# A change to a kernel

A Trainium2 kernel in raw Bass. Each change is traced through the code before it is run; then its result is given, and at the end why.

## The inputs

From the reference program:

~~~python
D_MODEL = 1024
BATCH = 1
SEQ = 1024
DEPTH = 1
DEC_BATCH = 1
DEC_SEQ = 64
PAST_LEN = 512
CHUNK = 64
EPS = 1e-6
GLA_HEADS = 4
GLA_DK = 64
GLA_DV = 128
GLA_RANK = 16
GLA_TAU = 16.0
FOX_HEADS = 8
FOX_DH = 64
MEM_HEADS = 4
MEM_DH = 128
N_MEM = 256
N_BRANCH = 3
BRANCH_W = 512
Q_BLOCK = 128
PEER_HEADS = 8
N_KEYS = 128
N_EXPERTS = N_KEYS * N_KEYS
PEER_TOPK = 16
PEER_DKEY = 256
PEER_DHALF = PEER_DKEY // 2
PEER_TOK_BLOCK = 128
IN_SIZES = (GLA_HEADS * GLA_DK, GLA_HEADS * GLA_DK, GLA_HEADS * GLA_DV, GLA_HEADS * GLA_DV, GLA_RANK,
            FOX_HEADS * FOX_DH, FOX_HEADS * FOX_DH, FOX_HEADS * FOX_DH, FOX_HEADS,
            MEM_HEADS * MEM_DH, N_BRANCH * D_MODEL)
IN_TOTAL = sum(IN_SIZES)
kernel_name = "hybrid_gla_fox_mem_peer_stream_step"
~~~

The reference program's inputs, by name, type and shape:

~~~text
x_prompt: float32 [1, 1024, 1024]
x_sample: float32 [1, 64, 1024]
mem_prompt: float32 [1, 256, 1024]
cache_fox_k: float32 [1, 1, 512, 8, 64]
cache_fox_v: float32 [1, 1, 512, 8, 64]
cache_fox_logf: float32 [1, 1, 512, 8]
state_gla: float32 [1, 1, 4, 64, 128]
cache_mem_k: float32 [1, 1, 256, 4, 128]
cache_mem_v: float32 [1, 1, 256, 4, 128]
g_attn: float32 [1, 1024]
w_in: float32 [1, 1024, 6680]
gla_w_a2: float32 [1, 16, 256]
gla_b_a: float32 [1, 256]
gla_g_out: float32 [1, 128]
fox_b_f: float32 [1, 8]
fox_g_q: float32 [1, 64]
fox_g_k: float32 [1, 64]
mem_g_q: float32 [1, 128]
mem_g_in: float32 [1, 1024]
mem_w_kv: float32 [1, 1024, 1024]
mem_g_k: float32 [1, 128]
w_branch: float32 [1, 3, 512, 1024]
w_out: float32 [1, 1024, 1024]
g_ffn: float32 [1, 1024]
peer_w_q: float32 [1, 1024, 2048]
peer_sub_keys: float32 [1, 8, 2, 128, 128]
peer_u: float32 [1, 16384, 1024]
peer_v: float32 [1, 16384, 1024]
~~~

## The kernel

This version passes the check below. Parts that the changes do not touch are left out, as marked.

~~~python
import concourse.bass as bass
from concourse import mybir
from contextlib import ExitStack
F32 = mybir.dt.float32
U32 = mybir.dt.uint32
I32 = mybir.dt.int32
ALU = mybir.AluOpType
ACT = mybir.ActivationFunctionType
AX = mybir.AxisListType
D = 1024
DT = D // 128
SEQ, SAMPLE_T, PAST = 1024, 64, 512
TOKENS = SEQ + SAMPLE_T
TILES = SEQ // 128
# ... lines 15 to 19 left out
FH, FD = 8, 64
MH, MD, NMEM = 4, 128, 256
MT = NMEM // 128
BW = 512
# ... lines 24 to 29 left out
def rows(tile, T):
    if isinstance(tile, int):
        return slice(tile * 128, tile * 128 + T)
    return bass.ds(tile * 128, T)
# ... lines 34 to 38 left out
    def sb(self, name, shape, dt=F32):
        return self.ctx.enter_context(self.nc.sbuf_tensor(f"{self.tag}_{name}", shape, dt))
    def pb(self, name, shape, dt=F32):
        return self.ctx.enter_context(self.nc.psum_tensor(f"{self.tag}_{name}", shape, dt))
    def sem(self, name):
        self.sems.append(self.ctx.enter_context(self.nc.semaphore(f"{self.tag}_{name}")))
        return self.sems[-1]
# ... lines 46 to 52 left out
def constants(nc, c):
    with nc.Block() as block:
        s = c.sem("const")
        @block.gpsimd
        def _(pool):
            n = [0]
            def step(ins):
# ... lines 60 to 84 left out
def input_projection(nc, c, x_all, g_attn, w_in1, proj, hT_spill):
    UN = 18
    RING = 6
    with ExitStack() as ctx:
        m = Scope(nc, ctx, "in")
        g_bc = m.sb("g_bc", [128, D])
        x_tile = [m.sb(f"x_tile{k}", [128, D]) for k in range(2)]
# ... lines 92 to 100 left out
        s_x = m.sem("s_x")
        s_w = [m.sem(f"s_w{k}") for k in range(2)]
        s_sq, s_std, s_rstd, s_h, s_tr, s_hT = (m.sem(n) for n in ("s_sq", "s_std", "s_rstd", "s_h", "s_tr", "s_hT"))
# ... lines 104 to 107 left out
        with nc.Block() as block:
            @block.sync
            def _(sp):
                sp.dma_start(g_bc[:, :], g_attn[0:1, :].broadcast_to([128, D])).then_inc(s_g, 16)
                def load(tile, T):
                    sp.dma_start(x_tile[0][:T, :], x_all[rows(tile, T), :]).then_inc(s_x, 16)
# ... lines 114 to 116 left out
                with sp.Fori(1, TILES) as t:
                    sp.wait_ge(s_h, t)
                    load(t, 128)
                sp.wait_ge(s_h, TILES)
# ... lines 121 to 123 left out
                def store_chunks(b, load_more):
                    for u in range(UN):
# ... lines 126 to 128 left out
                        sp.dma_start(proj[tile * 128:tile * 128 + T, bass.ds(chunk * PW, PW)],
                                     out[:T, u % RING, :]).then_inc(s_put[u % RING], 16)
# ... lines 131 to 141 left out
            def _(pe):
                def transposes(tile, T):
                    pe.wait_ge(s_h, tile + 1)
# ... lines 145 to 168 left out
            def evacuate(eng, parity, copy):
                eng.sem_inc(s_ev[parity], 3)
                with eng.Fori(0, P_CHUNKS // 2) as b:
                    for u in range(parity, UN, 2):
                        T = 128 if u % 9 < TILES else SAMPLE_T
                        eng.wait_ge(s_mm, b * UN + u + 1)
                        eng.wait_ge(s_put[u % RING], 16 * (b * 3 + u // RING + 1))
                        copy(out[:T, u % RING, :], p_mm[u % RING][:T, :PW]).then_inc(s_ev[parity], 1)
            @block.scalar
            def _(act):
                def stats(tile, T):
                    act.wait_ge(s_x, 16 * (tile + 1))
                    nc.scalar.activation(squares[:T, :], x_tile[0][:T, :], ACT.Square,
                                         accum_out=stat[:T, 0:1]).then_inc(s_sq, 1)
                    act.wait_ge(s_sq, tile + 1)
                    nc.scalar.activation(stat[:T, 1:2], stat[:T, 0:1], ACT.Sqrt, bias=c.eps[:T, :],
                                         scale=1.0 / D).then_inc(s_std, 1)
                    act.wait_ge(s_tr, tile + 1)
                    nc.scalar.copy(hT[:, :, bass.ds(tile * 128, T)],
                                   p_tr[:, :].rearrange("p (a b) -> p a b", b=128)[:, :, :T]).then_inc(s_hT, 1)
# ... lines 189 to 195 left out
            def _(dve):
                dve.wait_ge(s_g, 16)
                def norm(tile, T):
                    dve.wait_ge(s_std, tile + 1)
                    nc.vector.reciprocal(stat[:T, 2:3], stat[:T, 1:2]).then_inc(s_rstd, 1)
# ... lines 201 to 203 left out
                    nc.vector.scalar_tensor_tensor(out=h_tile[:T, :], in0=x_tile[0][:T, :], scalar=stat[:T, 2:3],
                                                   in1=g_bc[:T, :], op0=ALU.mult, op1=ALU.mult).then_inc(s_h, 1)
# ... lines 206 to 213 left out
def memory_projection(nc, c, mem, g_in, w_kv, g_k, mem_k, mem_v):
    with ExitStack() as ctx:
# ... lines 216 to 230 left out
        s_g, s_w, s_x, s_sq, s_std, s_h, s_tr, s_hT = (m.sem(n) for n in (
# ... lines 232 to 234 left out
        with nc.Block() as block:
            @block.sync
            def _(sp):
                sp.dma_start(x[:, :, :], mem.rearrange("(a p) d -> p a d", p=128)).then_inc(s_x, 16)
                sp.dma_start(g_bc[:, :], g_in[0:1, :].broadcast_to([128, D])).then_inc(s_g, 16)
                sp.dma_start(gk_bc[:, :], g_k[0:1, :].broadcast_to([128, MD])).then_inc(s_g, 16)
# ... lines 241 to 247 left out
            def _(pe):
                for a in range(MT):
                    pe.wait_ge(s_h, a + 1)
# ... lines 251 to 265 left out
            def _(act):
                act.wait_ge(s_x, 16)
                for a in range(MT):
                    if a:
                        act.wait_ge(s_sq, a)
                    nc.scalar.activation(squares[:, :], x[:, a, :], ACT.Square,
                                         accum_out=stat[:, a, 0:1]).then_inc(s_sq, 1)
                for a in range(MT):
                    act.wait_ge(s_sq, a + 1)
                    nc.scalar.activation(stat[:, a, 1:2], stat[:, a, 0:1], ACT.Sqrt, bias=c.eps[:, :],
                                         scale=1.0 / D).then_inc(s_std, 1)
# ... lines 277 to 280 left out
                for a in range(MT):
# ... lines 282 to 285 left out
                    nc.scalar.activation(kst[:, a, MH:2 * MH], kst[:, a, 0:MH], ACT.Sqrt, bias=c.eps[:, :],
                                         scale=1.0 / MD).then_inc(s_kstd, 1)
            @block.vector
            def _(dve):
                n = [0]
                def link(ins):
                    n[0] += 1
                    ins.then_inc(s_d, 1)
                    dve.wait_ge(s_d, n[0])
                dve.wait_ge(s_g, 32)
                for a in range(MT):
                    dve.wait_ge(s_std, a + 1)
                    link(nc.vector.reciprocal(stat[:, a, 2:3], stat[:, a, 1:2]))
                    nc.vector.scalar_tensor_tensor(out=h[:, a, :], in0=x[:, a, :], scalar=stat[:, a, 2:3],
                                                   in1=g_bc[:, :], op0=ALU.mult, op1=ALU.mult).then_inc(s_h, 1)
                for a in range(MT):
                    dve.wait_ge(s_ksq, a + 1)
                    nc.vector.tensor_reduce(out=kst[:, a, 0:MH], in_=ksq[:, a, :].rearrange("p (h d) -> p h d", h=MH),
                                            axis=AX.X, op=ALU.add).then_inc(s_kss, 1)
# ... lines 305 to 310 left out
                    nc.vector.tensor_tensor(out=k3, in0=k3, in1=gk_bc[:, :].unsqueeze(1).broadcast_to([128, MH, MD]),
                                            op=ALU.mult).then_inc(s_kn, 1)
        m.retire()
def mixers(nc, c, proj, small, caches, mem_k, mem_v, outs, oT_spill):
# ... lines 315 to 319 left out
    with ExitStack() as ctx:
# ... lines 321 to 351 left out
        S = [m.sb(f"S{k}", [GDK, GH, GDV]) for k in range(2)]
# ... lines 353 to 363 left out
        diag = m.sb("diag", [128, FH, 128])
# ... lines 365 to 368 left out
        PP = m.sb("PP", [128, FH, 128])
# ... lines 370 to 377 left out
        p_y = m.pb("p_y", [128, BW])
# ... lines 379 to 403 left out
        with nc.Block() as block:
            @block.sync
            def _(sp):
                for dst, src, n in ((wa2[:, :], w_a2[0], None), (ba_bc[:, :], b_a, 256), (go_bc[:, :], g_out, GDV),
                                    (bf_bc[:, :], b_f, FH), (gq_bc[:, :], g_q, FD), (gk_bc[:, :], g_k, FD),
                                    (gm_bc[:, :], g_mq, MD)):
                    sp.dma_start(dst, src if n is None else src[0:1, :].broadcast_to([128, n])).then_inc(s["par"], 16)
                def load_P(t, T):
                    if not at0(t):
                        sp.wait_ge(s["ogl"], t)
                    sp.dma_start(P[:T, :], proj[rows(t, T), :]).then_inc(s["P"], 16)
# ... lines 415 to 457 left out
                for u in range(PAST_TILES):
# ... lines 459 to 463 left out
                    sp.dma_start(k_aug[:, :, 0:FD], h3(ck[rows(u, 128), :], FH)).then_inc(s["ck"], 16)
                    sp.dma_start(ls[:, 256:264], clf[rows(u, 128), :]).then_inc(s["ck"], 16)
# ... lines 466 to 485 left out
            def _(pe):
# ... lines 487 to 521 left out
                def values(t, n, half, slot, T, Tk):
                    b = pv_base(t)
                    pe.wait_ge(s_pts[half], b + n + 2)
                    alone()
                    for h in range(HH):
                        hh = half * HH + h
                        if isinstance(slot, int):
                            v = V[:Tk, slot, hh * FD:(hh + 1) * FD]
                        else:
                            v = V[:Tk, bass.ds(slot, 1), hh * FD:(hh + 1) * FD].squeeze(1)
                        mm = nc.tensor.matmul(p_of[:T, hh * FD:(hh + 1) * FD], PT[:Tk, hh, :T], v,
                                              start=False, stop=True, skip_group_check=True)
                    mm.then_inc(s_pv[half], 1)
                def scores(t, n, half, k0, T, Tk):
                    pe.wait_ge(s_free[half], qk_base(t) + n + 1)
                    alone()
                    for h in range(HH):
                        hh = half * HH + h
                        mm = nc.tensor.matmul(p_h[half][:T, h, :Tk], qT[:, hh, :T], kT[:, hh, bass.ds(k0, Tk)],
                                              start=True, stop=True)
                    mm.then_inc(s_qk[half], 1)
                def tile(t, T, prior, gla_chunks):
# ... lines 544 to 590 left out
                    for h in range(GH):
# ... lines 592 to 594 left out
                        for ch in range(gla_chunks):
                            r = slice(ch * CHUNK, (ch + 1) * CHUNK)
                            mm = nc.tensor.matmul(o[r, :], qkdT[:, h, r], S[ch][:, h, :], start=False, stop=True,
                                                  skip_group_check=True)
# ... lines 599 to 680 left out
            def _(act):
                def tile(t, T, prior, gla_chunks):
                    u = key_step(t)
                    n = [0]
                    def link(ins):
                        n[0] += 1
                        ins.then_inc(s["a"], 1)
                        act.wait_ge(s["a"], n[0])
                    act.wait_ge(s["P"], 16 * (t + 1))
                    act.sem_inc(s["astep"], 1)
                    act.sem_clear(s["a"])
# ... lines 692 to 694 left out
                    nc.scalar.copy(gaT[:, :T], p_y[:GRANK, :T]).then_inc(s["gaT"], 1)
# ... lines 696 to 703 left out
                    nc.scalar.activation(sig[:T, :], P[:T, GG:GG + BW], ACT.Exp, scale=-1.0).then_inc(s["sig"], 1)
# ... lines 705 to 709 left out
                    nc.scalar.activation(ebl[:, :], p_y[:GDK, 16:24], ACT.Exp).then_inc(s["eb"], 1)
# ... lines 711 to 725 left out
                    for h in range(MH):
                        last = nc.scalar.activation(pm[:T, h, :], p_tr[:T, h * NMEM:(h + 1) * NMEM], ACT.Exp,
                                                    bias=mstat[:T, h:h + 1], accum_out=mstat[:T, MH + h:MH + h + 1])
                    last.then_inc(s["pm"], 1)
# ... lines 730 to 732 left out
                    def exps(n, k, half, src, Tk):
# ... lines 734 to 736 left out
                        for h in range(HH):
                            hh = half * HH + h
                            last = nc.scalar.activation(PP[:T, hh, :Tk], src[h], ACT.Exp, bias=fmax[:T, 2, hh:hh + 1],
                                                        accum_out=rsum[:T, hh:hh + 1])
                        last.then_inc(s_p[half], 1)
# ... lines 742 to 772 left out
            def _(dve):
# ... lines 774 to 780 left out
                def tile(t, T, prior, gla_chunks):
                    u = key_step(t)
                    n = [0]
                    def link(ins):
                        n[0] += 1
                        ins.then_inc(s["d"], 1)
                        dve.wait_ge(s["d"], n[0])
# ... lines 788 to 791 left out
                    dve.sem_clear(s["d"])
# ... lines 793 to 826 left out
                    nc.vector.tensor_scalar(out=la[:T, :], in0=ls[:T, 0:256], scalar1=1.0 / GLA_TAU, scalar2=None,
                                            op0=ALU.mult).then_inc(s["la"], 1)
# ... lines 829 to 846 left out
                    for h in range(GH):
                        last = nc.vector.copy_predicated(attT[:T, h, :T], c.upto_chunk[:T, :T].bitcast(I32),
                                                         p_g[:T, h * 128:h * 128 + T])
                    last.then_inc(s["att"], 1)
# ... lines 851 to 857 left out
                    for h in range(GH):
                        last = nc.vector.scalar_tensor_tensor(
                            out=S[1][:, h, :], in0=S[0][:, h, :], scalar=ebl[:, 2 * h:2 * h + 1],
                            in1=p_x[:GDK, h * GDV:(h + 1) * GDV], op0=ALU.mult, op1=ALU.add)
                    last.then_inc(s["S1"], 1)
# ... lines 863 to 865 left out
                    if gla_chunks == 2:
# ... lines 867 to 869 left out
                        for h in range(GH):
                            last = nc.vector.scalar_tensor_tensor(
                                out=S[0][:, h, :], in0=S[1][:, h, :], scalar=ebl[:, 2 * h + 1:2 * h + 2],
                                in1=p_y[:GDK, h * GDV:(h + 1) * GDV], op0=ALU.mult, op1=ALU.add)
                        last.then_inc(s["S2"], 1)
# ... lines 875 to 877 left out
                    nc.vector.tensor_tensor(out=h3(tmp[:T, :], GH), in0=h3(p_g[:T, :], GH), in1=bc(48, GH, GDV),
                                            op=ALU.mult).then_inc(s["og"], 1)
# ... lines 880 to 898 left out
                    nc.vector.tensor_tensor(out=h3(o_all[:T, 2 * BW:3 * BW], MH), in0=h3(p_g[:T, :], MH),
                                            in1=mstat[:T, 2 * MH:3 * MH].unsqueeze(2).broadcast_to([T, MH, MD]),
                                            op=ALU.mult).then_inc(s["omem"], 1)
                    for half in range(2):
                        hs = slice(half * HH, half * HH + HH)
                        dve.wait_ge(s_qk[half], qk_base(t) + 1)
                        nc.vector.tensor_tensor(out=diag[:T, hs, :T], in0=p_h[half][:T, :, :T],
                                                in1=c.future[:T, :T].unsqueeze(1).broadcast_to([T, HH, T]),
                                                op=ALU.add).then_inc(s["dg"], 1)
# ... lines 908 to 911 left out
                    if not (isinstance(prior, int) and prior == 0):
                        with dve.Fori(0, prior) as j:
                            dve.sem_clear(s["e"])
# ... lines 915 to 925 left out
                    nc.vector.tensor_scalar(out=fmax[:T, 2, :], in0=fmax[:T, 0, :], scalar1=-1.0, scalar2=None,
                                            op0=ALU.mult).then_inc(s["neg"], 1)
# ... lines 928 to 951 left out
                    nc.vector.tensor_tensor(out=h3(o_all[:T, BW:2 * BW], FH), in0=h3(p_of[:T, :], FH),
                                            in1=rl[:T, :].unsqueeze(2).broadcast_to([T, FH, FD]), op=ALU.mult)\
# ... lines 954 to 962 left out
                nc.vector.tensor_scalar(out=gq_bc[:, :], in0=gq_bc[:, :], scalar1=FD ** -0.5, scalar2=None,
                                        op0=ALU.mult).then_inc(s["gq"], 1)
                nc.vector.tensor_scalar(out=gm_bc[:, :], in0=gm_bc[:, :], scalar1=MD ** -0.5, scalar2=None,
                                        op0=ALU.mult).then_inc(s["gq"], 1)
# ... lines 967 to 972 left out
                dve.sem_clear(s["d"])
                n = [0]
                def link(ins):
                    n[0] += 1
                    ins.then_inc(s["d"], 1)
                    dve.wait_ge(s["d"], n[0])
# ... lines 979 to 988 left out
def gated_mix(nc, c, hT_spill, oT_spill, w_gate, w_br, mixT):
# ... lines 990 to 993 left out
    with ExitStack() as ctx:
# ... lines 995 to 1004 left out
        s_h, s_o, s_mm, s_sg, s_pr, s_part, s_step = (m.sem(n) for n in (
            "s_h", "s_o", "s_mm", "s_sg", "s_pr", "s_part", "s_step"))
# ... lines 1007 to 1010 left out
        with nc.Block() as block:
            @block.sync
            def _(sp):
                def load(k, dd):
                    if isinstance(dd, int):
# ... lines 1016 to 1021 left out
                sp.dma_start(hT[:, :, :], hT_spill.rearrange("p (a b) -> p a b", a=DT)).then_inc(s_h, 16)
# ... lines 1023 to 1030 left out
            def _(pe):
                pe.wait_ge(s_h, 16)
# ... lines 1033 to 1058 left out
            def _(dve):
                dve.sem_inc(s_pr, 3)
                with dve.Fori(0, DT // 2) as b:
                    for v, e, n, tc in units():
# ... lines 1063 to 1065 left out
                        nc.vector.tensor_tensor(out=to[tc][:, :N], in0=sg[tc][:, :N], in1=p_b[tc][:, :N],
                                                op=ALU.mult).then_inc(s_pr, 1)
                        dve.wait_ge(s_pr, b * UN + v + 4)
                        if n:
# ... lines 1070 to 1072 left out
                            nc.vector.tensor_tensor(out=out, in0=acc[tc][:, :N], in1=part[tc][:, :N], op=ALU.add)\
# ... lines 1074 to 1076 left out
def output_projection(nc, c, x_all, w_out, mixT, x1):
    with ExitStack() as ctx:
        m = Scope(nc, ctx, "out")
        w = m.sb("w", [128, DT, D])
        mt = [m.sb(f"mt{k}", [128, DT, 128]) for k in range(2)]
        x = [m.sb(f"x{k}", [128, D]) for k in range(2)]
        y = [m.sb(f"y{k}", [128, D]) for k in range(2)]
        p_o = [m.pb(f"p_o{k}", [128, D]) for k in range(2)]
        s_w, s_mt, s_mm, s_y, s_yfree, s_step = (m.sem(n) for n in (
            "s_w", "s_mt", "s_mm", "s_y", "s_yfree", "s_step"))
        s_x = [m.sem(f"s_x{k}") for k in range(2)]
        s_put = [m.sem(f"s_put{k}") for k in range(2)]
        with nc.Block() as block:
            @block.sync
            def _(sp):
                def load(k, t, T):
                    sp.dma_start(x[k][:T, :], x_all[rows(t, T), :]).then_inc(s_x[k], 16)
                def store(k, t, T):
                    sp.wait_ge(s_y, t + 1)
                    sp.dma_start(x1[rows(t, T), :], y[k][:T, :]).then_inc(s_put[k], 16)
# ... lines 1097 to 1141 left out
            def _(dve):
                dve.sem_inc(s_yfree, 2)
                def add(k, t, T):
                    dve.wait_ge(s_mm, t + 3)
                    dve.wait_ge(s_x[k], (t - k) * 8 + 16)
                    dve.wait_ge(s_put[k], (t - k) * 8 + 16)
                    nc.vector.tensor_tensor(out=y[k][:T, :], in0=p_o[k][:T, :], in1=x[k][:T, :], op=ALU.add)\
# ... lines 1149 to 1151 left out
                with dve.Fori(0, TILES // 2) as b:
                    for k in range(2):
                        add(k, b * 2 + k, 128)
                add(0, TILES, SAMPLE_T)
        m.retire()
def peer(nc, c, x1, g_ffn, w_qT, sub_kT, uv, y):
    HEADS, TOPK, NK = 8, 16, 128
    SLOTS = 16
    RING = 8
    GROUP = 2
    NG = SLOTS // GROUP
    NEG = -3.0e38
    ctx = ExitStack()
    with ctx:
        m = Scope(nc, ctx, "peer")
        sb, pb, sem = m.sb, m.pb, m.sem
        ident, iota16, eps_col = c.ident, c.iota16, c.eps
        gf_bc = sb("gf_bc", [128, D])
        skT = sb("skT", [128, 16, NK])
# ... lines 1171 to 1176 stand in the diff
        junk_a = sb("junk_a", [128, D])
        stat = sb("stat", [128, 4])
        sc = sb("sc", [128, 256])
        sc_rep = sb("sc_rep", [128, 256])
        v16 = sb("v16", [128, 2, TOPK])
        i16 = sb("i16", [128, 2, TOPK], U32)
        i16f = sb("i16f", [128, 2, TOPK])
        cand = sb("cand", [128, TOPK * TOPK])
        cand_rep = sb("cand_rep", [128, TOPK * TOPK])
        top = sb("top", [128, TOPK])
        pos = sb("pos", [128, TOPK], U32)
        posab = sb("posab", [128, 2, TOPK], U32)
        posabf = sb("posabf", [128, 2, TOPK])
        onehot = sb("onehot", [128, 2, TOPK, TOPK])
        isel = sb("isel", [128, 2, TOPK])
        smx = sb("smx", [128, 4])
        ex = sb("ex", [128, TOPK])
        idx_all = sb("idx_all", [128, HEADS * TOPK], U32)
        g_all = sb("g_all", [128, HEADS * TOPK])
        idx_now = sb("idx_now", [128, SLOTS], U32)
        g_now = sb("g_now", [128, SLOTS])
        dots = sb("dots", [128, SLOTS])
        gel = sb("gel", [128, SLOTS])
        wgt = sb("wgt", [128, SLOTS])
        diag = sb("diag", [128, RING, 128])
        ring = sb("ring", [128, RING, 2 * D])
        ysb = sb("ysb", [128, D])
        p_y = pb("p_y", [128, D])
        p_s = pb("p_s", [128, 512])
        p_t = pb("p_t", [128, D])
        s_gf = sem("s_gf")
        s_sk = sem("s_sk")
        s_wq = [sem(f"s_wq{j}") for j in range(2)]
# ... lines 1210 to 1215 stand in the diff
        s_rstd = sem("s_rstd")
        s_hcur = sem("s_hcur")
        s_tr = sem("s_tr")
        s_hT = sem("s_hT")
        s_res = sem("s_res")
        s_scores = sem("s_scores")
        s_sc = sem("s_sc")
        s_sfree = sem("s_sfree")
        s_top = sem("s_top")
        s_ex = sem("s_ex")
# ... lines 1226 to 1228 left out
        s_slot = [sem(f"s_slot{j}") for j in range(RING)]
        s_dot = sem("s_dot")
        s_diag = sem("s_diag")
        s_vdone = sem("s_vdone")
        s_yev = sem("s_yev")
        s_out = sem("s_out")
        s_dch = sem("s_dch")
        s_ach = sem("s_ach")
        s_step = {e: sem(f"s_step_{k}") for k, e in (("dve", nc.vector), ("pe", nc.tensor), ("pool", nc.gpsimd))}
        block = ctx.enter_context(nc.Block())
        def apart(eng):
            eng.sem_inc(s_step[eng], 1)
        @block.sync
        def _(sp):
            sp.dma_start(gf_bc[:, :], g_ffn[0:1, :].broadcast_to([128, D])).then_inc(s_gf, 16)
            sp.dma_start(skT[:, :, :], sub_kT.rearrange("h c k -> c h k")).then_inc(s_sk, 16)
            for j in range(2):
                sp.dma_start(wq_buf[j][:, :], w_qT[j * 128:(j + 1) * 128, :]).then_inc(s_wq[j], 16)
            with sp.Fori(1, 8) as pair:
                for j in range(2):
                    sp.wait_ge(s_rw_mm, pair * 2 + j - 1)
# ... lines 1250 to 1267 stand in the diff
        @block.gpsimd
        def _(pool):
            def gather_head(tile, r, T):
                n = tile * HEADS + r
                pool.wait_ge(s_idx, n + 1)
                for half in range(2):
                    c = half * RING
                    pool.tensor_copy(idx_now[:T, c:c + RING],
                                     idx_all[:T, bass.ds(r * TOPK + c, RING)]).then_inc(s_idxcp, 1)
                    pool.wait_ge(s_idxcp, 2 * n + half + 1)
                    for j in range(RING):
                        if j % GROUP == 0:
                            k = n * NG + half * (RING // GROUP) + j // GROUP - RING // GROUP + 1
                            first = isinstance(n, int) and k <= 0
                            if not first:
                                pool.wait_ge(s_vdone, k)
                                apart(pool)
                        nc.gpsimd.indirect_dma_start(
                            out=ring[:T, j, :], out_offset=None, in_=uv[:, :],
                            in_offset=bass.IndirectOffsetOnAxis(ap=idx_now[:T, c + j:c + j + 1], axis=0)
                        ).then_inc(s_slot[j], 16)
            gather_head(0, 0, 128)
            with pool.Fori(1, HEADS) as r:
                gather_head(0, r, 128)
            with pool.Fori(1, TILES) as i:
                with pool.Fori(0, HEADS) as r:
                    gather_head(i, r, 128)
            with pool.Fori(0, HEADS) as r:
                gather_head(TILES, r, SAMPLE_T)
        @block.tensor
        def _(pe):
# ... lines 1299 to 1309 left out
            def prep(tile, T):
                pe.wait_ge(s_h, tile + 1)
                if not (isinstance(tile, int) and tile == 0):
                    pe.wait_ge(s_hT, tile)
                    apart(pe)
                for dt in range(DT):
                    mm = nc.tensor.transpose(p_t[:, dt * 128:dt * 128 + T], h_next[:T, dt * 128:(dt + 1) * 128],
                                             ident[:T, :T])
                mm.then_inc(s_tr, 1)
                pe.wait_ge(s_hT, tile + 1)
                apart(pe)
            def scores(tile, r, T):
                n = tile * HEADS + r
                pe.wait_ge(s_sc, n + 1)
                apart(pe)
                for dt in range(DT):
                    mm = nc.tensor.matmul(p_s[:T, 0:256], hT[:, dt, :T], route_w[:, dt, bass.ds(r * 256, 256)],
                                          start=dt == 0, stop=dt == DT - 1)
# ... lines 1328 to 1367 stand in the diff
            act.sem_inc(s_sc, 1)
            act.sem_inc(s_out, 16)
            with act.Fori(0, 16) as hp:
# ... lines 1371 to 1383 stand in the diff
            def route(tile, r, T):
                n = tile * HEADS + r
                act.wait_ge(s_scores, n + 1)
                act.wait_ge(s_sfree, n + 1)
                nc.scalar.copy(sc[:T, :], p_s[:T, 0:256]).then_inc(s_sc, 1)
            def soften(tile, r, T):
                n = tile * HEADS + r
# ... lines 1391 to 1411 stand in the diff
                nc.scalar.copy(g_now[:T, :], g_all[:T, bass.ds(r * TOPK, TOPK)]).then_inc(s_gcp, 1)
                act.wait_ge(s_gcp, n + 1)
            def finish(tile, T):
# ... lines 1415 to 1442 stand in the diff
            dve.sem_inc(s_sfree, 1)
            dve.sem_inc(s_yev, 2)
            dve.wait_ge(s_gf, 16)
            def prep(tile, T):
                dve.wait_ge(s_std, tile + 1)
                if not (isinstance(tile, int) and tile == 0):
                    dve.wait_ge(s_tr, tile)
                nc.vector.reciprocal(stat[:T, 2:3], stat[:T, 1:2]).then_inc(s_rstd, 1)
# ... lines 1451 to 1523 stand in the diff
            def finish(tile, T):
                dve.wait_ge(s_vdone, (tile + 1) * HEADS * NG)
                dve.wait_ge(s_out, 16 * tile + 16)
# ... lines 1527 to 1549 stand in the diff
        c = Scope(nc, ctx, "c")
        c.ident, c.ones, c.upto, c.upto_chunk, c.after_chunk, c.future = (
            c.sb(n, [128, 128]) for n in ("ident", "ones", "upto", "upto_chunk", "after_chunk", "future"))
        c.chunk_of = c.sb("chunk_of", [128, 2])
        c.eps, c.one = c.sb("eps", [128, 1]), c.sb("one", [128, 1])
        c.zero_row = c.sb("zero_row", [1, BW])
        c.iota16 = c.sb("iota16", [128, 16])
        proj = nc.dram_tensor("proj", (TOKENS, P_COLS), F32, kind="Internal").ap()
        hT_spill = nc.dram_tensor("hT_spill", (128, DT * TOKENS), F32, kind="Internal").ap()
        oT_spill = nc.dram_tensor("oT_spill", (BRANCHES, 128, 4, TOKENS), F32, kind="Internal").ap()
        x1 = nc.dram_tensor("x1", (TOKENS, D), F32, kind="Internal").ap()
# ... lines 1561 to 1568 left out
        with ExitStack() as inner:
            mixT = inner.enter_context(nc.sbuf_tensor("mixT", [128, DT, TOKENS], F32))
            gated_mix(nc, c, hT_spill, oT_spill, t["w_gate"], t["w_br"], mixT)
            output_projection(nc, c, t["x_all"], t["w_out"], mixT, x1)
        peer(nc, c, x1, t["g_ffn"], t["w_qT"], t["sub_kT"], t["uv"], out["y"])
def kernel(x_prompt, x_sample, mem_prompt, cache_fox_k, cache_fox_v, cache_fox_logf, state_gla,
# ... lines 1575 to 1581 left out
    laid = {
        "x_all": np.concatenate([a(x_prompt)[0], a(x_sample)[0]], axis=0),
# ... lines 1584 to 1601 left out
        "uv": np.concatenate([a(peer_u)[0], a(peer_v)[0]], axis=1),
    }
    shapes = {"y": (TOKENS, D), "k_p": (SEQ, BW), "v_p": (SEQ, BW), "lf_p": (SEQ, FH), "st_p": (GH, GDK, GDV),
# ... lines 1605 to 1613 left out
    return (o["y"][:SEQ].reshape(1, SEQ, D), o["y"][SEQ:].reshape(1, SAMPLE_T, D),
# ... lines 1615 to 1619 left out
~~~

## The check

Each version is built for the chip and then run in the instruction-level simulator with its race detector on. The run must end, and the outputs must be finite and agree with the reference within bounds. A version can fail by a data race, a semaphore race, a deadlock, NaN or inf, wrong values, a read of memory that it has not written, or a refusal by the build. The simulator fills memory that was never written with NaN and refuses most reads of bytes that still belong to an earlier tile.

## Change 1, to the kernel above

~~~diff
--- before.py
+++ after.py
@@ -1171,6 +1171,7 @@
         wq_buf = [sb(f"wq_buf{j}", [128, D]) for j in range(2)]
         route_w = sb("route_w", [128, DT, 16 * NK])
         x_tile = sb("x_tile", [128, D])
+        x_res = sb("x_res", [128, D])
         h_next = sb("h_next", [128, D])
         h_cur = sb("h_cur", [128, D])
         hT = sb("hT", [128, DT, 128])
@@ -1210,6 +1211,7 @@
         s_rw_mm = sem("s_rw_mm")
         s_rw = sem("s_rw")
         s_x = sem("s_x")
+        s_xres = sem("s_xres")
         s_sq = sem("s_sq")
         s_std = sem("s_std")
         s_h = sem("s_h")
@@ -1250,18 +1252,26 @@
                     sp.dma_start(wq_buf[j][:, :], w_qT[bass.ds((pair * 2 + j) * 128, 128), :]).then_inc(s_wq[j], 16)
             def load_x(tile, T):
                 if not (isinstance(tile, int) and tile == 0):
+                    sp.wait_ge(s_h, tile)
+                sp.dma_start(x_tile[:T, :], x1[rows(tile, T), :]).then_inc(s_x, 16)
+            def load_res(tile, T):
+                if not (isinstance(tile, int) and tile == 0):
                     sp.wait_ge(s_res, tile)
-                sp.dma_start(x_tile[:T, :], x1[rows(tile, T), :]).then_inc(s_x, 16)
+                sp.dma_start(x_res[:T, :], x1[rows(tile, T), :]).then_inc(s_xres, 16)
             def store_y(tile, T):
                 sp.wait_ge(s_yev, 2 * (tile + 2))
                 sp.dma_start(y[rows(tile, T), :], ysb[:T, :]).then_inc(s_out, 16)
             load_x(0, 128)
+            load_res(0, 128)
             load_x(1, 128)
+            load_res(1, 128)
             with sp.Fori(0, TILES - 2) as i:
                 load_x(i + 2, 128)
                 store_y(i, 128)
+                load_res(i + 2, 128)
             load_x(TILES, SAMPLE_T)
             store_y(TILES - 2, 128)
+            load_res(TILES, SAMPLE_T)
             store_y(TILES - 1, 128)
             store_y(TILES, SAMPLE_T)
             sp.wait_ge(s_out, 16 * (TILES + 2))
@@ -1328,40 +1338,48 @@
                 mm.then_inc(s_scores, 1)
             def residual(tile, T):
                 pe.wait_ge(s_yev, 2 * tile + 2)
+                pe.wait_ge(s_xres, 16 * (tile + 1))
                 apart(pe)
                 for c in range(2):
                     mm = nc.tensor.matmul(p_y[:T, c * 512:(c + 1) * 512], ident[:T, :T],
-                                          x_tile[:T, c * 512:(c + 1) * 512], start=True, stop=True)
+                                          x_res[:T, c * 512:(c + 1) * 512], start=True, stop=True)
                 mm.then_inc(s_res, 1)
-            def values(tile, r, T):
+            def values(tile, r, T, q):
                 n = tile * HEADS + r
-                for q in range(NG):
-                    pe.wait_ge(s_diag, n * NG + q + 1)
-                    apart(pe)
-                    for k in range(GROUP):
-                        j = (q * GROUP + k) % RING
-                        for c in range(2):
-                            mm = nc.tensor.matmul(p_y[:T, c * 512:(c + 1) * 512], diag[:T, j, :T],
-                                                  ring[:T, j, D + c * 512:D + (c + 1) * 512],
-                                                  start=False, stop=True, skip_group_check=True)
-                    mm.then_inc(s_vdone, 1)
+                pe.wait_ge(s_diag, n * NG + q + 1)
+                apart(pe)
+                for k in range(GROUP):
+                    j = (q * GROUP + k) % RING
+                    for c in range(2):
+                        mm = nc.tensor.matmul(p_y[:T, c * 512:(c + 1) * 512], diag[:T, j, :T],
+                                              ring[:T, j, D + c * 512:D + (c + 1) * 512],
+                                              start=False, stop=True, skip_group_check=True)
+                mm.then_inc(s_vdone, 1)
+            def values_and_scores(tile, r, T, T_next):
+                values(tile, r, T, 0)
+                scores(tile + 1, r, T_next)
+                for q in range(1, NG):
+                    values(tile, r, T, q)
             prep(0, 128)
             with pe.Fori(0, HEADS) as r:
                 scores(0, r, 128)
-            with pe.Fori(0, TILES - 1) as i:
-                residual(i, 128)
-                prep(i + 1, 128)
+            residual(0, 128)
+            prep(1, 128)
+            with pe.Fori(0, TILES - 2) as i:
                 with pe.Fori(0, HEADS) as r:
-                    scores(i + 1, r, 128)
-                    values(i, r, 128)
+                    values_and_scores(i, r, 128, 128)
+                residual(i + 1, 128)
+                prep(i + 2, 128)
+            with pe.Fori(0, HEADS) as r:
+                values_and_scores(TILES - 2, r, 128, 128)
             residual(TILES - 1, 128)
             prep(TILES, SAMPLE_T)
             with pe.Fori(0, HEADS) as r:
-                scores(TILES, r, SAMPLE_T)
-                values(TILES - 1, r, 128)
+                values_and_scores(TILES - 1, r, 128, SAMPLE_T)
             residual(TILES, SAMPLE_T)
             with pe.Fori(0, HEADS) as r:
-                values(TILES, r, SAMPLE_T)
+                for q in range(NG):
+                    values(TILES, r, SAMPLE_T, q)
         @block.scalar
         def _(act):
             act.sem_inc(s_rw, 1)
@@ -1371,13 +1389,14 @@
                 act.wait_ge(s_rw_mm, hp + 1)
                 nc.scalar.copy(route_w[:, :, bass.ds(hp * NK, NK)],
                                p_t[:, :].rearrange("p (a b) -> p a b", b=NK)).then_inc(s_rw, 1)
-            def prep(tile, T):
+            def stats(tile, T):
                 act.wait_ge(s_x, 16 * (tile + 1))
                 nc.scalar.activation(junk_a[:T, :], x_tile[:T, :], ACT.Square,
                                      accum_out=stat[:T, 0:1]).then_inc(s_sq, 1)
                 act.wait_ge(s_sq, tile + 1)
                 nc.scalar.activation(stat[:T, 1:2], stat[:T, 0:1], ACT.Sqrt, bias=eps_col[:T, :],
                                      scale=1.0 / D).then_inc(s_std, 1)
+            def take_hT(tile, T):
                 act.wait_ge(s_tr, tile + 1)
                 nc.scalar.copy(hT[:, :, :T],
                                p_t[:, :].rearrange("p (a b) -> p a b", b=128)[:, :, :T]).then_inc(s_hT, 1)
@@ -1391,21 +1410,20 @@
                 act.wait_ge(s_top, n + 1)
                 nc.scalar.activation(ex[:T, :], top[:T, :], ACT.Exp, bias=smx[:T, 0:1],
                                      accum_out=smx[:T, 1:2]).then_inc(s_ex, 1)
-            def weigh(tile, r, T):
+            def weigh(tile, r, T, q):
                 n = tile * HEADS + r
-                for q in range(NG):
-                    c = q * GROUP
-                    act.wait_ge(s_dot, n * NG + q + 1)
-                    nc.scalar.activation(gel[:T, c:c + GROUP], dots[:T, c:c + GROUP], ACT.Gelu).then_inc(s_ach, 1)
-                    act.wait_ge(s_ach, (n * NG + q) * 2 + 1)
-                    for k in range(GROUP):
-                        last = nc.scalar.mul(wgt[:T, c + k:c + k + 1], gel[:T, c + k:c + k + 1],
-                                             g_now[:T, c + k:c + k + 1])
-                    last.then_inc(s_ach, 1)
-                    act.wait_ge(s_ach, (n * NG + q) * 2 + 2)
-                    for k in range(GROUP):
-                        last = nc.scalar.mul(diag[:T, (c + k) % RING, :T], ident[:T, :T], wgt[:T, c + k:c + k + 1])
-                    last.then_inc(s_diag, 1)
+                c = q * GROUP
+                act.wait_ge(s_dot, n * NG + q + 1)
+                nc.scalar.activation(gel[:T, c:c + GROUP], dots[:T, c:c + GROUP], ACT.Gelu).then_inc(s_ach, 1)
+                act.wait_ge(s_ach, (n * NG + q) * 2 + 1)
+                for k in range(GROUP):
+                    last = nc.scalar.mul(wgt[:T, c + k:c + k + 1], gel[:T, c + k:c + k + 1],
+                                         g_now[:T, c + k:c + k + 1])
+                last.then_inc(s_ach, 1)
+                act.wait_ge(s_ach, (n * NG + q) * 2 + 2)
+                for k in range(GROUP):
+                    last = nc.scalar.mul(diag[:T, (c + k) % RING, :T], ident[:T, :T], wgt[:T, c + k:c + k + 1])
+                last.then_inc(s_diag, 1)
             def take_g(tile, r, T):
                 n = tile * HEADS + r
                 act.wait_ge(s_idx, n + 1)
@@ -1415,28 +1433,40 @@
                 act.wait_ge(s_vdone, (tile + 1) * HEADS * NG)
                 act.wait_ge(s_out, 16 * tile + 16)
                 nc.scalar.copy(ysb[:T, 512:1024], p_y[:T, 512:1024]).then_inc(s_yev, 1)
-            prep(0, 128)
+            def weigh_and_route(tile, r, T, T_next):
+                take_g(tile, r, T)
+                weigh(tile, r, T, 0)
+                route(tile + 1, r, T_next)
+                for q in range(1, 5):
+                    weigh(tile, r, T, q)
+                soften(tile + 1, r, T_next)
+                for q in range(5, NG):
+                    weigh(tile, r, T, q)
+            stats(0, 128)
+            take_hT(0, 128)
             with act.Fori(0, HEADS) as r:
                 route(0, r, 128)
                 soften(0, r, 128)
-            with act.Fori(0, TILES - 1) as i:
-                prep(i + 1, 128)
+            stats(1, 128)
+            take_hT(1, 128)
+            with act.Fori(0, TILES - 2) as i:
                 with act.Fori(0, HEADS) as r:
-                    route(i + 1, r, 128)
-                    take_g(i, r, 128)
-                    soften(i + 1, r, 128)
-                    weigh(i, r, 128)
+                    weigh_and_route(i, r, 128, 128)
+                stats(i + 2, 128)
                 finish(i, 128)
-            prep(TILES, SAMPLE_T)
+                take_hT(i + 2, 128)
             with act.Fori(0, HEADS) as r:
-                route(TILES, r, SAMPLE_T)
-                take_g(TILES - 1, r, 128)
-                soften(TILES, r, SAMPLE_T)
-                weigh(TILES - 1, r, 128)
+                weigh_and_route(TILES - 2, r, 128, 128)
+            stats(TILES, SAMPLE_T)
+            finish(TILES - 2, 128)
+            take_hT(TILES, SAMPLE_T)
+            with act.Fori(0, HEADS) as r:
+                weigh_and_route(TILES - 1, r, 128, SAMPLE_T)
             finish(TILES - 1, 128)
             with act.Fori(0, HEADS) as r:
                 take_g(TILES, r, SAMPLE_T)
-                weigh(TILES, r, SAMPLE_T)
+                for q in range(NG):
+                    weigh(TILES, r, SAMPLE_T, q)
             finish(TILES, SAMPLE_T)
         @block.vector
         def _(dve):
@@ -1451,73 +1481,101 @@
                 dve.wait_ge(s_rstd, tile + 1)
                 nc.vector.scalar_tensor_tensor(out=h_next[:T, :], in0=x_tile[:T, :], scalar=stat[:T, 2:3],
                                                in1=gf_bc[:T, :], op0=ALU.mult, op1=ALU.mult).then_inc(s_h, 1)
-            def pick(tile, r, T, gathering):
+            def linked(ins, k):
+                ins.then_inc(s_dch, 1)
+                dve.wait_ge(s_dch, k)
+            def best_of_side(tile, r, T, p):
                 n = tile * HEADS + r
-                step = [0]
-                def link(ins):
-                    step[0] += 1
-                    ins.then_inc(s_dch, 1)
-                    dve.wait_ge(s_dch, step[0])
-                dve.wait_ge(s_sc, n + 2)
-                apart(dve)
-                dve.sem_clear(s_dch)
-                for p in range(2):
-                    s, rep = sc[:T, p * NK:(p + 1) * NK], sc_rep[:T, p * NK:(p + 1) * NK]
-                    lo, hi = v16[:T, p, 0:8], v16[:T, p, 8:16]
-                    link(nc.vector.max(lo, s))
-                    nc.vector.max_index(i16[:T, p, 0:8], lo, s)
-                    link(nc.vector.match_replace(rep, lo, s, NEG))
-                    link(nc.vector.max(hi, rep))
-                    last = nc.vector.max_index(i16[:T, p, 8:16], hi, rep)
-                link(last)
-                link(nc.vector.tensor_copy(i16f[:T, :, :], i16[:T, :, :]))
+                if p == 0:
+                    dve.wait_ge(s_sc, n + 2)
+                    apart(dve)
+                    dve.sem_clear(s_dch)
+                s, rep = sc[:T, p * NK:(p + 1) * NK], sc_rep[:T, p * NK:(p + 1) * NK]
+                lo, hi = v16[:T, p, 0:8], v16[:T, p, 8:16]
+                linked(nc.vector.max(lo, s), 4 * p + 1)
+                nc.vector.max_index(i16[:T, p, 0:8], lo, s)
+                linked(nc.vector.match_replace(rep, lo, s, NEG), 4 * p + 2)
+                linked(nc.vector.max(hi, rep), 4 * p + 3)
+                linked(nc.vector.max_index(i16[:T, p, 8:16], hi, rep), 4 * p + 4)
+            def best_sums_first(tile, r, T):
+                n = tile * HEADS + r
+                nc.vector.tensor_copy(i16f[:T, :, :], i16[:T, :, :])
                 nc.vector.tensor_tensor(
                     out=cand[:T, :].rearrange("p (a b) -> p a b", b=TOPK),
                     in0=v16[:T, 0, :].unsqueeze(2).broadcast_to([T, TOPK, TOPK]),
                     in1=v16[:T, 1, :].unsqueeze(1).broadcast_to([T, TOPK, TOPK]), op=ALU.add).then_inc(s_sfree, 1)
                 dve.wait_ge(s_sfree, n + 2)
                 apart(dve)
-                link(nc.vector.max(top[:T, 0:8], cand[:T, :]))
+                linked(nc.vector.max(top[:T, 0:8], cand[:T, :]), 9)
                 nc.vector.tensor_scalar(out=smx[:T, 0:1], in0=top[:T, 0:1], scalar1=-1.0, scalar2=None, op0=ALU.mult)
                 nc.vector.max_index(pos[:T, 0:8], top[:T, 0:8], cand[:T, :])
-                link(nc.vector.match_replace(cand_rep[:T, :], top[:T, 0:8], cand[:T, :], NEG))
+                linked(nc.vector.match_replace(cand_rep[:T, :], top[:T, 0:8], cand[:T, :], NEG), 10)
+            def best_sums_second(tile, r, T):
+                n = tile * HEADS + r
                 nc.vector.max(top[:T, 8:16], cand_rep[:T, :]).then_inc(s_top, 1)
                 dve.wait_ge(s_top, n + 1)
                 apart(dve)
-                link(nc.vector.max_index(pos[:T, 8:16], top[:T, 8:16], cand_rep[:T, :]))
+                linked(nc.vector.max_index(pos[:T, 8:16], top[:T, 8:16], cand_rep[:T, :]), 11)
                 nc.vector.tensor_single_scalar(posab[:T, 0, :], pos[:T, :], 4, ALU.logical_shift_right)
-                link(nc.vector.tensor_single_scalar(posab[:T, 1, :], pos[:T, :], 15, ALU.bitwise_and))
-                link(nc.vector.tensor_copy(posabf[:T, :, :], posab[:T, :, :]))
+                linked(nc.vector.tensor_single_scalar(posab[:T, 1, :], pos[:T, :], 15, ALU.bitwise_and), 12)
+                linked(nc.vector.tensor_copy(posabf[:T, :, :], posab[:T, :, :]), 13)
+            def expert_numbers(tile, r, T, gathering):
+                n = tile * HEADS + r
                 oh = onehot[:T, :, :, :].rearrange("p s k a -> p (s k) a")
-                link(nc.vector.tensor_tensor(
+                linked(nc.vector.tensor_tensor(
                     out=oh, in0=iota16[:T, :].unsqueeze(1).broadcast_to([T, 32, 16]),
                     in1=posabf[:T, :, :].rearrange("p s k -> p (s k)").unsqueeze(2).broadcast_to([T, 32, 16]),
-                    op=ALU.is_equal))
-                link(nc.vector.tensor_tensor(
+                    op=ALU.is_equal), 14)
+                linked(nc.vector.tensor_tensor(
                     out=onehot[:T, :, :, :], in0=onehot[:T, :, :, :],
-                    in1=i16f[:T, :, :].unsqueeze(2).broadcast_to([T, 2, TOPK, TOPK]), op=ALU.mult))
-                link(nc.vector.tensor_reduce(out=isel[:T, :, :].rearrange("p s k -> p (s k)"), in_=oh,
-                                             axis=AX.X, op=ALU.add))
+                    in1=i16f[:T, :, :].unsqueeze(2).broadcast_to([T, 2, TOPK, TOPK]), op=ALU.mult), 15)
+                linked(nc.vector.tensor_reduce(out=isel[:T, :, :].rearrange("p s k -> p (s k)"), in_=oh,
+                                               axis=AX.X, op=ALU.add), 16)
+            def softmax_weights(tile, r, T, gathering):
+                n = tile * HEADS + r
                 if gathering:
                     dve.wait_ge(s_idxcp, 2 * (n - HEADS + 1))
                     dve.wait_ge(s_gcp, n - HEADS + 1)
                 nc.vector.scalar_tensor_tensor(out=idx_all[:T, bass.ds(r * TOPK, TOPK)], in0=isel[:T, 0, :],
                                                scalar=float(NK), in1=isel[:T, 1, :], op0=ALU.mult, op1=ALU.add)
                 dve.wait_ge(s_ex, n + 1)
-                link(nc.vector.reciprocal(smx[:T, 2:3], smx[:T, 1:2]))
+                linked(nc.vector.reciprocal(smx[:T, 2:3], smx[:T, 1:2]), 17)
                 nc.vector.tensor_scalar(out=g_all[:T, bass.ds(r * TOPK, TOPK)], in0=ex[:T, :],
                                         scalar1=smx[:T, 2:3], scalar2=None, op0=ALU.mult).then_inc(s_idx, 1)
-            def dot(tile, r, T):
+            def dot(tile, r, T, q):
                 n = tile * HEADS + r
-                for q in range(NG):
-                    for k in range(GROUP):
-                        c = q * GROUP + k
-                        dve.wait_ge(s_slot[c % RING], 32 * n + 16 * (c // RING + 1))
-                        last = nc.vector.tensor_tensor_reduce(
-                            out=ring[:T, c % RING, 0:D], in0=ring[:T, c % RING, 0:D], in1=h_cur[:T, :], scale=1.0, scalar=0.0,
-                            op0=ALU.mult, op1=ALU.add, accum_out=dots[:T, c:c + 1])
-                    last.then_inc(s_dot, 1)
+                for k in range(GROUP):
+                    c = q * GROUP + k
+                    dve.wait_ge(s_slot[c % RING], 32 * n + 16 * (c // RING + 1))
+                    last = nc.vector.tensor_tensor_reduce(
+                        out=ring[:T, c % RING, 0:D], in0=ring[:T, c % RING, 0:D], in1=h_cur[:T, :], scale=1.0,
+                        scalar=0.0, op0=ALU.mult, op1=ALU.add, accum_out=dots[:T, c:c + 1])
+                last.then_inc(s_dot, 1)
+            def pick(tile, r, T):
+                best_of_side(tile, r, T, 0)
+                best_of_side(tile, r, T, 1)
+                best_sums_first(tile, r, T)
+                best_sums_second(tile, r, T)
+                expert_numbers(tile, r, T, False)
+                softmax_weights(tile, r, T, False)
+            def dot_and_pick(tile, r, T, T_next):
+                dot(tile, r, T, 0)
+                dot(tile, r, T, 1)
+                best_of_side(tile + 1, r, T_next, 0)
+                dot(tile, r, T, 2)
+                best_of_side(tile + 1, r, T_next, 1)
+                dot(tile, r, T, 3)
+                best_sums_first(tile + 1, r, T_next)
+                dot(tile, r, T, 4)
+                best_sums_second(tile + 1, r, T_next)
+                dot(tile, r, T, 5)
+                expert_numbers(tile + 1, r, T_next, True)
+                dot(tile, r, T, 6)
+                softmax_weights(tile + 1, r, T_next, True)
+                dot(tile, r, T, 7)
             def keep_h(tile, T):
+                if not (isinstance(tile, int) and tile == 0):
+                    dve.wait_ge(s_dot, tile * HEADS * NG)
                 dve.wait_ge(s_h, tile + 1)
                 nc.vector.tensor_copy(h_cur[:T, :], h_next[:T, :]).then_inc(s_hcur, 1)
                 dve.wait_ge(s_hcur, tile + 1)
@@ -1527,23 +1585,27 @@
                 nc.vector.tensor_copy(ysb[:T, 0:512], p_y[:T, 0:512]).then_inc(s_yev, 1)
             prep(0, 128)
             with dve.Fori(0, HEADS) as r:
-                pick(0, r, 128, False)
-            with dve.Fori(0, TILES - 1) as i:
-                keep_h(i, 128)
-                prep(i + 1, 128)
+                pick(0, r, 128)
+            keep_h(0, 128)
+            prep(1, 128)
+            with dve.Fori(0, TILES - 2) as i:
                 with dve.Fori(0, HEADS) as r:
-                    pick(i + 1, r, 128, True)
-                    dot(i, r, 128)
+                    dot_and_pick(i, r, 128, 128)
+                keep_h(i + 1, 128)
+                prep(i + 2, 128)
                 finish(i, 128)
+            with dve.Fori(0, HEADS) as r:
+                dot_and_pick(TILES - 2, r, 128, 128)
             keep_h(TILES - 1, 128)
             prep(TILES, SAMPLE_T)
+            finish(TILES - 2, 128)
             with dve.Fori(0, HEADS) as r:
-                pick(TILES, r, SAMPLE_T, True)
-                dot(TILES - 1, r, 128)
+                dot_and_pick(TILES - 1, r, 128, SAMPLE_T)
+            keep_h(TILES, SAMPLE_T)
             finish(TILES - 1, 128)
-            keep_h(TILES, SAMPLE_T)
             with dve.Fori(0, HEADS) as r:
-                dot(TILES, r, SAMPLE_T)
+                for q in range(NG):
+                    dot(TILES, r, SAMPLE_T, q)
             finish(TILES, SAMPLE_T)
 def program(nc, t, out):
     with ExitStack() as ctx:
~~~

### Trace

1. Hunks in order.
 - SBUF: `x_res` [128, 1024] fp32 is added.
 - Semaphore `s_xres` is added.
 - SP: `load_x` now waits on `s_h`. `load_res` fills `x_res` behind `s_res`, and the order of loads and stores changes.
 - PE: `residual` reads `x_res`. `values` takes one q, and `scores(tile + 1)` sits behind group 0. The tile loop runs TILES-2 = 6 trips with one more unrolled tile after it.
 - ACT: `prep` splits into `stats` and `take_hT`, and `weigh` takes one q. `route` follows group 0, `soften` follows group 4, and `finish` sits between `stats` and `take_hT`.
 - DVE: `pick` is cut into six parts with fixed `s_dch` numbers, placed between the dots. `keep_h` gains a `s_dot` wait and moves, as do `prep` and `finish`.

2. Space. `route_w` 65536 + `ring` 65536 + `skT` 8192 + `wq_buf` 8192 = 147456 bytes. Ten buffers of 4096 (`gf_bc`, `x_tile`, `x_res`, `h_next`, `h_cur`, `hT`, `junk_a`, `diag`, `ysb`, and one spare for the score and candidate pairs) give 40960. `onehot` 2048, small tiles about 2400 and constants about 5200 bring roughly 198000. The Trainium skill's SBUF page gives about 208 KiB usable, some 212992 bytes, so it fits. PSUM is unchanged: `p_y` 2 banks, `p_t` 2, `p_s` 1.

3. `x_tile` reuse. Can `load_x(2)` overwrite tile 1 too soon? It waits `s_h` >= 2, the completion of DVE `prep(1)`. That prep waited `s_std` >= 2, which ACT raises after waiting `s_sq` >= 2 on the Square. Both readers are done, and PE no longer reads `x_tile`. The columns of `stat` are covered too, since `stats(2)` waits `s_x` >= 48, behind that same `s_h`.

4. `x_res` reuse. `load_res(t)` waits `s_res` >= t, so `residual(t-1)` has finished. `residual(t)` waits `s_xres` >= 16(t+1). Only one load on each of `s_x` and `s_xres` is in flight at a time, so no partial DMA counts mix.

5. `s_dch` numbering. Side 0 gives 1 to 4, side 1 gives 5 to 8, then 9, 10, 11, 12, 13, 14, 15, 16 and 17. The old count was three per side, then 7 for `last` and 8 for the copy, then 9 to 17. Both sums agree, and the dots never touch `s_dch`. `dve.sem_clear(s_dch)` for the next head comes after DVE itself waited for 17, so the clear is ordered.

6. The `i16f` copy lost its own link. Who orders it before step 15 reads it? The candidate add follows it on DVE and DVE waits `s_sfree` >= n + 2 for that add. The Trainium skill's PSUM page describes the VectorE queue as strict FIFO, and its Vector page says the next op does not start until the pipe empties, so the copy is complete when a later op has completed. Numbers 9 to 14 are waited for as well. The copy's source `i16` was complete at 4 and 8. The candidate add reads `v16`, whose last part completed at 7.

7. One head by hand, tile 0, r 0: n = 0, next n' = 8.
 - DVE runs dots 0 and 1, then `best_of_side` waits `s_sc` >= 10. `s_sc` starts at 1, stands at 9 after eight routes, and becomes 10 with `route(1, 0)`.
 - ACT reaches that route after `weigh` 0, which needs only dot 0. It needs `s_scores` >= 9 and `s_sfree` >= 9. The latter is 1 initial + 8 picks = 9.
 - PE reaches `scores(1, 0)` after `values` 0, which needs `s_diag` >= 1, and it waits `s_sc` >= 9. No cycle exists.

8. Ring refill in that head. Dot 4 needs slots 0 and 1 a second time. Pool waits `s_vdone` with k = 0 + 4 + 0 - 4 + 1 = 1, met by `values` 0. Dot 5 needs 2, so `weigh` 1, which follows `route` and dot 1. Dots 6 and 7 need `values` 2 and 3, fed by dots 2 and 3. All of these are earlier in DVE order. Closed.

9. `soften` and its mates. Could ACT wait for `s_top` while DVE waits for ACT? ACT passes `weigh` 4 after dot 4; DVE then runs `best_sums_second` with no ACT wait and raises `s_top`. ACT exponentiates and raises `s_ex`. DVE needs `s_ex` in `softmax_weights`, after dot 6. Dot 6 depends on `values` 2 only, which precedes `soften`. Then ACT does `weigh` 5 to 7, with dot 7 coming after `softmax_weights`. No cycle.

10. `g_all` and `idx_all` overwrites. `softmax_weights(1, 0)` waits `s_idxcp` >= 2(8-8+1) = 2 and `s_gcp` >= 1. Pool's half-1 copy precedes the gathers that dot 6 already used. `take_g(0, 0)` is the first thing ACT does in the head. Both waits are met, and they protect the old head's values. `top`, `smx` and `ex` are guarded by `s_ex` on DVE and by `s_top` on ACT.

11. `g_now`, `dots`, `diag`. `take_g` for the next head follows `weigh` 7, where ACT waited `s_ach` on the muls reading `g_now`. A next-head dot 0 waits `s_slot[0]`, whose gather waited `s_vdone` for group 4 of this head, so `diag` and `dots` from group 0 are consumed.

12. Tile boundary, i = 0.
 - DVE: `keep_h(1)` waits `s_dot` >= 64, all readers of the old `h_cur`, and `s_h` >= 2. `h_next` still holds tile 1, and only then does `prep(2)` write it, behind `s_hcur` and `s_tr` >= 2.
 - ACT: `stats(2)` gives `s_std` 3, then `finish(0)` waits `s_vdone` >= 64.
 - PE: `residual(1)` waits `s_yev` >= 4, initial 2 plus both finishes, and `s_xres` >= 32; then `prep(2)` waits `s_h` >= 3.
 - ACT `take_hT(2)` comes after its `finish(0)`, so PE's need for that finish is not behind PE's transpose. `hT` is overwritten only after `s_tr` >= 3, issued after all scores of tile 1; PE matmuls complete in program order per the Trainium skill's TensorE page.

13. SP order at that boundary. `load_x(2)` needs `s_h` >= 2 and follows `load_res(1)`, which needs `s_res` >= 1. Both occur before head work. `store_y(0)` waits `s_yev` >= 4, then `load_res(2)` waits `s_res` >= 2, met by `residual(1)`. In a middle trip, i = 3, `load_x(5)` follows `load_res(4)`, which needs `residual(3)`, already ahead of the heads of tile 3. It holds.

14. Ends. PE scores run 0 to 8 and values 0 to 8. ACT stats cover 0, 1, 2 to 7, 8; finishes 0 to 5, 6, 7, 8. DVE keeps 0, 1 to 6, 7, 8, with preps to match. SP stores 0 to 8; `s_out` ends at 16 + 144 = 160 = 16 * (8 + 2). `load_res(8)` needs `s_res` >= 8, `residual(7)`, which needs `finish(6)`; DVE has that after `prep(8)`, fed by `load_x(8)`, which SP issues first.

15. `p_y` accumulation. `residual(0)` uses `start=True` on both banks; later `scores` and transposes hit `p_s` and `p_t` only, so its bits and data survive until `values`. `finish` has ACT and DVE on separate banks, and `residual` waits for both.

16. Weighing. No fault was found. The riskiest access is the moved `keep_h(i + 1)` with `prep(i + 2)` following, closed by `dve.wait_ge(s_dot, tile * HEADS * NG)` and `dve.wait_ge(s_hcur, tile + 1)`. The riskiest wait is `s_ex` among the dots, closed by `soften` standing before `weigh` 5. The forecast is that it passes.

Verdict before the run: it passes the check (chance of passing: 90 in 100).

### Result

The version passed the check.

## Why change 1 passed

A near version failed with a data race:

~~~text
RaceCondition: Single-core race (core 0)
WRITE(peer_h_cur) without proper synchronization with prior op READ(peer_h_cur) which is DVE instruction #1666, but this WRITE is only synchronized with DVE instructions through #1662.
Prior Instruction I-6245 : DVE TENSOR_TENSOR_REDUCE wait:S[peer_s_slot7]>=R[DVE_tmp_6191] out=[dt.float32@peer_ring_set+14336:[[16384, 128], [1, 1024]], dt.float32@peer_dots_set+15:[[16, 128], [1, 1]]] in=[dt.float32@peer_ring_set+14336:[[16384, 128], [1, 1024]], dt.float32@peer_h_cur_set:[[1024, 128], [1, 1024]], 0, 1] isa_opcode=174 verify=True op_name=TENSOR_TENSOR_REDUCE rd1_en=True subdim=0 shape=CustomDveShape.TTSS imm2=0.0 row=1 perf_max=0 stateful=False 
[cut]
~~~

From that version to this one:

~~~diff
--- before.py
+++ after.py
@@ -1575,4 +1575,6 @@
                 dot(tile, r, T, 7)
             def keep_h(tile, T):
+                if not (isinstance(tile, int) and tile == 0):
+                    dve.wait_ge(s_dot, tile * HEADS * NG)
                 dve.wait_ge(s_h, tile + 1)
                 nc.vector.tensor_copy(h_cur[:T, :], h_next[:T, :]).then_inc(s_hcur, 1)
~~~

The likeliest break is the move of `keep_h(i + 1, 128)` in front of `finish(i, 128)`. It overwrites `h_cur` straight after the last `dot(tile, r, T, 7)` of the old tile.

In the kernel before the change, `finish` stood between them. Its `dve.wait_ge(s_vdone, (tile + 1) * HEADS * NG)` implied that those reads had completed, through `s_dot`, `s_diag` and `s_vdone`.

`dve.wait_ge(s_dot, tile * HEADS * NG)` now does this. For `keep_h(1)` the count is 1 * 8 * 8 = 64, exactly the increments of tile 0's eight heads. The 64th sits on the final read, so it cannot be met early.

The near version differs only by that wait. Its message names WRITE(`peer_h_cur`) against a READ by DVE #1666, a TENSOR_TENSOR_REDUCE on `peer_s_slot7` with output `peer_dots_set+15`. That is the second reduce of group 7. The write was synchronized only through #1662. `s_h` does not help, because it counts an earlier `prep`.

The deciding rule comes from the message: queue order on DVE does not order a write after a read without a wait. The simulator pass settles nothing about how the chip would treat the pair.

The `s_xres` and `s_res` waits guard `x_res`, and `s_h` guards `x_tile`. The interleaved waits form no cycle.

The trace in hindsight. The forecast was right. Step 12 decided it: it found that `keep_h(1)` waits `s_dot` >= 64, "all readers of the old `h_cur`", and step 16 named that as the riskiest access.



Step 6 leans on the Vector page's pipe drain without heeding its warning that the drain is not a data-visibility fence. What closes it is the completed wait on the later candidate add; the run accepted that in the simulator only.

The result settles, for the simulator, the space estimate of step 2, the `s_dch` count up to 17 in step 5 and the absence of a cycle in steps 7 to 9 and 12 to 14. The totals in step 2 rest partly on rounded small tiles and are not confirmed byte by byte.

To carry over. When a change moves an overwrite ahead of the routine whose wait used to cover the last reads of that buffer, check for a wait whose count includes the final read, even when reader and writer share the Vector queue.
